# A change to a kernel

A Trainium2 kernel in raw Bass. Each change is traced through the code before it is run; then its result is given, and at the end why.

## The inputs

From the reference program:

~~~python
D_MODEL = 2048
BATCH = 1
SEQ = 256
DEPTH = 2
N_META = 16
N_A = DEPTH // 2
N_B = DEPTH - N_A
HG_KDIM = 128
HG_HEADS = D_MODEL // HG_KDIM
HG_FDIM = HG_HEADS * HG_KDIM
HG_VDIM = D_MODEL // HG_HEADS
CHUNK = 64
FOX_HEADS = 16
FOX_HDIM = D_MODEL // FOX_HEADS
Q_BLOCK = 128
EPS = 1e-6
MASK_VALUE = -1e30
DEPTH_2 = 1
HYENA_WIDTH = 1024
HYENA_ORDER = 2
HYENA_EMB = 33
HYENA_FILTER_HIDDEN = 64
HYENA_FAST_DECAY = 0.3
HYENA_SLOW_DECAY = 1.5
HYENA_TARGET = 1e-2
MLSTM_WIDTH = 1024
MLSTM_HEADS = 4
MLSTM_HEAD_DIM = MLSTM_WIDTH // MLSTM_HEADS
MLSTM_CHUNK = 128
N_MLSTM_GATES = 4 * MLSTM_HEADS
SHORT_CONV = 3
SHORT_CONV_CH = 3 * HYENA_WIDTH + 2 * MLSTM_WIDTH
IN_COLS = SHORT_CONV_CH + 2 * MLSTM_WIDTH + N_MLSTM_GATES + 2 * D_MODEL
FFN_HIDDEN = -(-8 * D_MODEL // (3 * 256)) * 256
RMS_EPS = 1e-6
_drawn_inputs = setup_inputs
def setup_inputs(seed=0):
    out = dict(first_inputs(seed))
    for name, value in second_inputs(seed + 1).items():
        if name != "x":
            out[name + "_2"] = value
    return out
def setup_inputs(seed=0):
    import zlib
    import numpy as np
    out = dict(_drawn_inputs(seed))
    spreads = {}
    factors = {'gamma_lb': 6.844,
     'a_norm': 3.129,
     'a_out_norm': 4.174,
     'kv_norm': 8.0,
     'fox_b_f': 4.451,
     'fox_k_norm': 8.0,
     'b_norm': 8.0,
     'b_q_norm': 8.0,
     'filt_freq1_2': 30.072,
     'filt_freq2_2': 30.968,
     'norm1_w_2': 8.0,
     'w_in_2': 3.483,
     'conv_w_2': 3.466,
     'conv_b_2': 64.0,
     'filt_w1_2': 3.624,
     'filt_b1_2': 4.386,
     'filt_w2_2': 3.616,
     'filt_b2_2': 8.0,
     'filt_w3_2': 3.584,
     'hyena_bias_2': 5.976,
     'mlstm_gate_bias_2': 64.0,
     'w_branch_a_2': 3.52,
     'w_branch_b_2': 64.0,
     'w_out_2': 3.473,
     'norm2_w_2': 64.0,
     'w_gate_up_2': 33.992,
     'w_down_2': 34.008}
    for name, (base, spread) in spreads.items():
        noise = np.random.default_rng([zlib.crc32(name.encode()), seed]).standard_normal(out[name].shape)
        drawn = base * np.exp(spread * noise) if base else spread * noise
        out[name] = jnp.asarray(drawn.astype(out[name].dtype))
    for name, factor in factors.items():
        out[name] = (out[name] * factor).astype(out[name].dtype)
    return out
~~~

## The kernel

This version passes the check below. Parts that the changes do not touch are left out, as marked.

~~~python
from contextlib import ExitStack
import numpy as np
import concourse.bass as bass
from concourse import mybir
F32 = mybir.dt.float32
F32R = mybir.dt.float32r
U32 = mybir.dt.uint32
ALU = mybir.AluOpType
ACT = mybir.ActivationFunctionType
X = mybir.AxisListType.X
P = 128
D = 2048
NT = D // P
META, SEQ = 16, 256
T = META + SEQ
HEADS = 16
HW = 1024
HT = HW // P
MH = 4
# ... lines 20 to 25 left out
RING = 4
CHUNK = 1024
# ... lines 28 to 33 stand in the diff
                  ("q_norm", NT), ("gamma0", NT), ("gamma1", NT), ("norm1", NT), ("norm2", NT),
                  ("norm_f", NT), ("hyena_bias", 2 * HT), ("conv_b", 40), ("conv_w", 120), ("b_f", 1),
# ... lines 36 to 47 left out
    def __init__(self, pairs, k_chunks, tok0, tokens, x_tile=0):
        self.c0, self.pairs, self.k_chunks = Product.chunks, pairs, k_chunks
        self.tok0, self.tokens, self.x_tile = tok0, tokens, x_tile
        self.use0 = list(Product.uses)
        self.full_rms = False
        self.shift = 0
# ... lines 54 to 65 left out
        self.c0, self.tok0, self.tokens = Product.chunks, tok0, tokens
        self.use0 = list(Product.uses)
        self.shift = 0
# ... lines 69 to 71 left out
    def __init__(self, n_tiles, tok0, tokens, per_tile=2):
        self.c0, self.n_tiles, self.tok0, self.tokens = Product.chunks, n_tiles, tok0, tokens
        self.per_tile = per_tile
        self.use0 = list(Product.uses)
        self.full_rms = False
        self.shift = 0
# ... lines 78 to 102 left out
        before = self.prologue + sum(a + b for a, b in self.fills[:i])
# ... lines 104 to 129 left out
def program(nc, stream, h_in, params, consts, masks_a, mask_fox, mask_ml, dft, windows, z_pos, w1, w2, w3, gain_f, out):
    prod = layout()
# ... lines 132 to 140 left out
    with ExitStack() as ctx:
        sems = {}
        def S(name):
            if name not in sems:
                sems[name] = ctx.enter_context(nc.semaphore(name))
            return sems[name]
        def sb(stack, name, shape, dt=F32):
            return stack.enter_context(nc.sbuf_tensor(name, shape, dt))
        raw = [sb(ctx, f"raw{i}", [P, CHUNK]) for i in range(RING)]
        hi = [sb(ctx, f"hi{i}", [P, CHUNK + 4 * STEP], F32R) for i in range(RING)]
        lo = [sb(ctx, f"lo{i}", [P, CHUNK + 4 * STEP], F32R) for i in range(RING)]
        H = sb(ctx, "H", [P, NT, T])
        par = sb(ctx, "par", [P, NPARAM])
        cst = sb(ctx, "cst", [P, 160])
        small = sb(ctx, "small", [P, 2, T])
        eps_t = sb(ctx, "eps_t", [P, 1])
# ... lines 157 to 162 stand in the diff
        PS = ctx.enter_context(nc.psum_tensor("PS", [P, 8, 512], F32))
        def pc(name, i, rows=slice(0, P)):
# ... lines 165 to 173 left out
        def one_hot(i):
            return cst[:, 128 + 15 - i:128 + 31 - i]
        def pick(i, rows):
            return cst[0:rows, i:i + 1].to_broadcast([rows, P])
        with ExitStack() as ph:
# ... lines 179 to 185 stand in the diff
            m_Y = sb(ph, "m_Y", [P, 2, 2 * P])
            m_F = sb(ph, "m_F", [P, 16])
            m_R = sb(ph, "m_R", [P, 2 * MH, 2])
# ... lines 189 to 195 stand in the diff
            f_gain = sb(ph, "f_gain", [P, D])
# ... lines 197 to 204 stand in the diff
            AV = sb(ph, "AV", [P, NT, T])
            AZ = sb(ph, "AZ", [P, 4, T])
# ... lines 207 to 211 left out
            AB = sb(ph, "AB", [P, NT, T])
# ... lines 213 to 215 left out
        with ExitStack() as ph:
# ... lines 217 to 221 left out
            F_row = sb(ph, "F_row", [HEADS, 6, T])
# ... lines 223 to 239 left out
        with ExitStack() as ph:
            MG = sb(ph, "MG", [P, 2 * NT, SEQ])
            HY = sb(ph, "HY", [P, 3 * HT, SEQ])
            MO = sb(ph, "MO", [P, HT, SEQ])
# ... lines 244 to 250 stand in the diff
            with ExitStack() as sub:
                w3_t = sb(sub, "w3_t", [P, 2, 512])
# ... lines 253 to 259 stand in the diff
            columns_mid = ((1, 2), (5, 6), (8, 9), (12, 13, 14))
            columns_last = (3, 7, 10, 15)
            columns_end = ((4,), (), (11,), ())
        with ExitStack() as ph:
            with ExitStack() as sub:
                g_scratch = sb(sub, "g_scratch", [P, NT, SEQ])
            g_hi_flat = sb(ph, "GH", [P, KICK + STEP + FT * SEQ], F32R)
# ... lines 267 to 295 stand in the diff
            return AZ[:, :, :] if g == 0 else AV[:, 4 * g - 4:4 * g, :]
        block = ctx.enter_context(nc.Block())
        for name in ("a_in", "a_out", "kv", "b_in", "b_out", "w2", "out2", "gate_up"):
# ... lines 299 to 308 left out
        hi_ready, lo_ready, chunk_used = S("hi_ready"), S("lo_ready"), S("chunk_used")
        bank_free = [S("bank_free0"), S("bank_free1")]
        def group_done(eng, q, p, gg):
            eng.wait_ge(chunk_used, q.index(p, gg, q.k_chunks - 1) + (RING + 1))
# ... lines 313 to 316 left out
        def bank_group(gg, n):
            return PS[:, 4 * gg:4 * gg + GROUP, 0:n]
        def follow(eng, q, chunk, before, parts, mid=lambda: None, at=2, early={}, late={}, ready=0, nth=2):
# ... lines 320 to 344 left out
        def _(sp):
# ... lines 346 to 350 left out
            sp.dma_start(par[:, 0:NT], params[:, 0:NT]).then_inc(S("params_landed"), 16)
            sp.dma_start(H[:, 0:2, :], h_in[:, 0:2, :]).then_inc(S("h_first"), 16)
            sp.dma_start(raw[0][:, 0:CHUNK // 2], stream[0, :, 0:CHUNK // 2]).then_inc(S("w_first"), 16)
            sp.dma_start(raw[0][:, CHUNK // 2:CHUNK], stream[0, :, CHUNK // 2:CHUNK]).then_inc(landed[0], 16)
# ... lines 355 to 365 left out
            with sp.Fori(1, n_chunks // RING) as r:
                for slot in range(RING):
                    sp.wait_ge(lo_ready, r * RING + (slot + 1))
# ... lines 369 to 378 left out
        def _(gp):
            gp.wait_ge(S("h_landed3"), 16)
            gp.dma_start(a_m[:, :, :], masks_a).then_inc(S("masks_a_landed"), 16)
            for h in range(HEADS):
# ... lines 383 to 385 left out
                gp.tensor_tensor(AB[:, h, :], AQ[:, h, :], AB[:, h, :], ALU.mult).then_inc(S("a_state_in"), 1)
            gp.wait_ge(S("xl_ready"), x_split["kv"])
# ... lines 388 to 393 left out
            gp.dma_start(ml_m[:, :, :, :], mask_ml).then_inc(S("mask_ml_landed"), 16)
# ... lines 395 to 397 left out
            gp.wait_ge(S("m_spread"), 2 * MH)
            gp.dma_start(dftm[:, :, :, :], dft).then_inc(S("dft_landed"), 16)
            def filter_bins(u):
                if u:
                    gp.wait_ge(S("y_prod"), u)
                for part in range(2):
                    gp.wait_ge(S("y_k"), 2 * u + part + 1)
                    even, odd = y_EO[:, part, 0, :], y_EO[:, part, 1, :]
                    gp.tensor_tensor(y_K[:, part, 0, :], even, odd, ALU.add).then_inc(S("y_bins"), 1)
                    gp.tensor_tensor(y_K[:, part, 1, :], even, odd, ALU.subtract).then_inc(S("y_bins"), 1)
# ... lines 408 to 417 left out
        def _(act):
            n_self = [0]
            def hi_part(flat, q, n, src):
                for dst, tiles in x_parts(flat, q, n):
                    ins = act.activation(dst, src[:, tiles, :], ACT.Copy)
                return ins
            def own(ins, name=None, count=None):
                if name is None:
                    n_self[0] += 1
                name, count = name or "act_own", count or n_self[0]
                ins.then_inc(S(name), 1)
                act.wait_ge(S(name), count)
            def chunk(q, p, gg, c):
# ... lines 431 to 441 stand in the diff
            def through(q, dst, p_first, func, name):
                def after(p, gg):
                    act.wait_ge(bank_free[gg], p + (q.use0[gg] + 2))
                    t = dst[:, bass.ds((p - p_first) * 8 + 4 * gg, 4), 0:q.tokens]
# ... lines 446 to 452 left out
            def input_piece(name, i, scratch, n, q, last_use):
                def do():
                    act.wait_ge(chunk_used, last_use(q))
                    act.wait_ge(S("xg_ready"), 16 * i + 4 * q + 4)
                    hi_part(x_hi_flat, q, n, scratch[:, 4 * q:4 * q + 4, 0:n])\
                        .then_inc(S("xh_ready"), 1)
# ... lines 459 to 473 left out
            def filter_sine(layer):
                act.wait_ge(S("f_arg"), layer + 1)
                own(act.activation(h2_sum[0:FILT, :] if layer else f_t[:, 1, :], f_t[:, 0, :], ACT.Sin), "f_sin", layer + 1)
                if layer:
                    back = slice(FILT, 2 * FILT)
                    act.activation(h2_dif[0:FILT, :], h2_sum[0:FILT, :], ACT.Copy).then_inc(S("h2_ready"), 1)
                    act.activation(h2_sum[back, 1:SEQ], h2_sum[0:FILT, 1:SEQ], ACT.Copy).then_inc(S("h2_ready"), 1)
                    act.activation(h2_dif[back, 1:SEQ], h2_sum[0:FILT, 1:SEQ], ACT.Copy, scale=-1.0).then_inc(S("h2_ready"), 1)
# ... lines 482 to 499 stand in the diff
                a_piece(3)()
# ... lines 501 to 522 left out
            def a_exps(h):
# ... lines 524 to 528 left out
                act.activation(AB[:, h, :], AB[:, h, :], ACT.Exp).then_inc(S("a_exp"), 1)
            def a_out_copy(h):
                act.wait_ge(S("a_o"), h + 1)
                act.activation(AF[:, h, :], PS[:, 7, 0:T], ACT.Square).then_inc(S("a_oe"), 1)
                act.activation(AQ[:, h, :], PS[:, 7, 0:T], ACT.Copy).then_inc(S("a_oe"), 1)
            def a_variance(h):
                act.wait_ge(S("a_osum"), h + 1)
                act.activation(AF[:, h, :], PS[:, 5, 0:T], ACT.Copy).then_inc(S("a_var"), 1)
            def a_silu(g):
                act.wait_ge(S("a_zout"), 4 * g + 4)
                act.activation(a_gates(g), a_gates(g), ACT.Silu).then_inc(S("a_gate"), 1)
            def a_inverse(g):
                act.wait_ge(S("a_var"), 4 * g + 4)
                v = AF[:, 4 * g:4 * g + 4, :]
                own(act.activation(v, v, ACT.Ln, bias=eps_t[:, :], scale=1.0 / P))
# ... lines 544 to 551 stand in the diff
                    tail()
                prep(q.c0 + k)
            act.wait_ge(S("a_summed"), HEADS)
            own(act.activation(dec[:, :, :], AB[:, :, 15::64], ACT.Exp), "a_decay", 1)
# ... lines 556 to 562 left out
            for i in range(HEADS):
# ... lines 564 to 569 left out
                act.activation(a_VT[s][:, 0:256], PS[:, 0, 128:384], ACT.Copy).then_inc(S("a_v"), 1)
                act.activation(a_VT[s][0:16, 256:384], PS[0:16, 0, 0:128], ACT.Copy).then_inc(S("a_v"), 1)
# ... lines 572 to 586 left out
            def a_first():
                act.wait_ge(chunk_used, prod["a_out"].c0 + RING - 1)
# ... lines 589 to 592 left out
            def a_rest():
# ... lines 594 to 596 left out
                act.wait_ge(chunk_used, prod["a_out"].c0 + RING)
# ... lines 598 to 606 left out
            def b_mid():
                act.wait_ge(S("f_abs"), 1)
                own(act.activation(F_row[:, 2, :], F_row[:, 1, :], ACT.Exp, scale=-1.0))
                act.activation(F_row[:, 3, :], F_row[:, 2, :], ACT.Ln, bias=ones[0:HEADS, 0:1]).then_inc(S("f_ln"), 1)
# ... lines 611 to 712 left out
            def silu_qk(p, gg):
                act.wait_ge(S("conv_step"), p * 24 + (12 * gg + 12))
                dst = QK[:, bass.ds((p - 3) * 8 + 4 * gg, 4), :]
# ... lines 716 to 817 left out
            def mixed_piece(k):
                act.wait_ge(S("mixed"), k + 1)
                act.wait_ge(chunk_used, prod["br_a" if k < 2 else "out2"].c0 + RING)
                hi_part(x_hi_flat, k, SEQ, MG[:, 4 * k:4 * k + 4, :])\
                    .then_inc(S("xh_ready"), 1)
# ... lines 823 to 832 left out
            def gate_up(p, gg):
                if gg == 0:
                    act.wait_ge(bank_free[0], p + (q.use0[0] + 2))
                    act.activation(g_s[:, :, :], g_s[:, :, :], ACT.Silu).then_inc(S("g_silu"), 1)
                else:
                    act.wait_ge(S("g_prod"), p + 1)
                    hi_part(g_hi_flat, p, SEQ, g_p[:, :, :]).then_inc(S("gh_ready"), 1)
# ... lines 840 to 867 left out
        def _(dve):
            n_self = [0]
            def own(ins, name=None, count=None):
                if name is None:
                    n_self[0] += 1
                name, count = name or "dve_own", count or n_self[0]
                ins.then_inc(S(name), 1)
                dve.wait_ge(S(name), count)
            def own_last(ins):
                n_self[0] += 1
                ins.then_inc(S("dve_own"), 1)
            def own_wait():
                dve.wait_ge(S("dve_own"), n_self[0])
            def chunk(q, p, gg, c):
# ... lines 882 to 907 stand in the diff
                    dve.tensor_scalar(scratch[:, t, 0:n], H[:, t, tok0:tok0 + n], pc(gain, t), None, ALU.mult)\
                        .then_inc(S("xg_ready"), 1)
            def residual(q, gain, scratch, tok0, n):
# ... lines 911 to 917 stand in the diff
                return after
            def input_piece(name, scratch, n, k):
                return lambda: lo_piece(name, k, scratch[:, 4 * k:4 * k + 4, 0:n], n)
            def input_pieces(name, i, gain, scratch, tok0, n, tail):
# ... lines 922 to 926 left out
                def fold(q):
                    dve.wait_ge(S("squares"), 4 * i + q + 1)
                    t = scratch[:, 0:4, 0:n]
                    own(dve.tensor_tensor(t, t, scratch[:, 4 * q:4 * q + 4, 0:n], ALU.add))
                def fold_rest():
                    fold(3)
                    t = scratch[:, 0:2, 0:n]
                    dve.tensor_tensor(t, t, scratch[:, 2:4, 0:n], ALU.add).then_inc(S("squares_folded"), 1)
# ... lines 935 to 942 stand in the diff
                lo_part(x_lo_flat, x_hi_flat, k, n, src).then_inc(S("xl_ready"), 1)
            def rms(i, n):
                dve.wait_ge(S("rms_ready"), i + 1)
                own(dve.reciprocal(small[:, 1, 0:n], small[:, 0, 0:n]))
            def split(name, src, n):
                for k in range(4):
                    lo_piece(name, k, src(k), n)
            dve.sem_inc(lo_ready, RING)
            dve.memset(small[:, 0, :], 0.0).then_inc(S("eps_set"), 1)
# ... lines 952 to 968 left out
            q = prod["a_in"]
            def a_gains(k):
                dve.wait_ge(S(f"h_landed{k}"), 16)
                gained(k, "a_norm", AB, 0, T)
            def a_rest(k):
                lo_piece("a_in", k, AB[:, 4 * k:4 * k + 4, :], T)
            def a_gain_pair(t0):
# ... lines 976 to 986 stand in the diff
                dve.wait_ge(chunk_used, 1)
                dve.wait_ge(S("first_act"), 1)
                first_lo(0).then_inc(S("first_dve"), 1)
                dve.wait_ge(S("first_act"), 2)
# ... lines 991 to 993 left out
                dve.wait_ge(hi_ready, 1)
                first_lo(1).then_inc(lo_ready, 1)
                dve.wait_ge(S("xh_ready"), 1)
# ... lines 997 to 1010 left out
            def a_first_sums():
# ... lines 1012 to 1014 left out
                dve.tensor_tensor(gam[:, 1, :], g0, gam[:, 0, :], ALU.subtract).then_inc(S("gam_diff"), 1)
                dve.tensor_tensor(gam[:, 2, :], g1, gam[:, 0, :], ALU.subtract).then_inc(S("gam_diff"), 1)
# ... lines 1017 to 1033 left out
            def forget(p, gg):
# ... lines 1035 to 1040 left out
                for h in hs:
                    dve.tensor_scalar(AF[:, h, :], AF[:, h, :], gam[:, 6, h:h + 1], gam[:, 5, h:h + 1],
                                      ALU.mult, ALU.add).then_inc(S("a_forget"), 1)
                dve.wait_ge(S("a_log"), quarter + 1)
                dve.tensor_scalar(AF[:, 4 * quarter:4 * quarter + 4, :], AF[:, 4 * quarter:4 * quarter + 4, :],
                                  -1.0, 1.0, ALU.mult, ALU.add).then_inc(S("a_keys"), 1)
# ... lines 1047 to 1050 left out
            def a_diffs(h):
# ... lines 1052 to 1059 left out
                dve.tensor_copy(w[:, 0, 0:META], AB[:, h, 0:META]).then_inc(S("a_diff"), 1)
                dve.tensor_tensor(w[:, 2, META:].rearrange("p (c t) -> p c t", c=4), last, chunks, ALU.subtract)\
                    .then_inc(S("a_diff"), 1)
                dve.tensor_tensor(w[:, 2, 0:META], AB[:, h, META - 1:META].to_broadcast([P, META]), AB[:, h, 0:META],
                                  ALU.subtract).then_inc(S("a_diff"), 1)
            def a_intra(h):
                w = a_W[h % 2]
                dve.wait_ge(S("a_exp"), 4 * (h + 1))
                dve.tensor_tensor(w[:, 0, :], AQ[:, h, :], w[:, 0, :], ALU.mult).then_inc(S("a_intra"), 1)
# ... lines 1069 to 1087 left out
            def a_states(h):
# ... lines 1089 to 1095 left out
                for c in range(1, 4):
                    ins = dve.scalar_tensor_tensor(out=ss[:, c, :], in0=ss[:, c - 1, :], scalar=dec[:, h, c:c + 1],
                                                   in1=PS[:, 6, 128 * c:128 * c + 128], op0=ALU.mult,
                                                   op1=ALU.add)
# ... lines 1100 to 1102 left out
                        ins.then_inc(S("a_state"), 1)
            def a_gate_out(tile):
# ... lines 1105 to 1112 stand in the diff
                    own_last(dve.scalar_tensor_tensor(out=AQ[:, h, :], in0=AQ[:, h, :], scalar=pc("a_out_norm", h),
                                                      in1=AF[:, h, :], op0=ALU.mult, op1=ALU.mult))
                own_wait()
                dve.wait_ge(S("a_gate"), g + 1)
                dst = AQ[:, 4 * g:4 * g + 4, :]
                dve.tensor_tensor(dst, dst, a_gates(g), ALU.mult).then_inc(S("a_gated"), 1)
            def a_split(g):
                lo_piece("a_out", g, AQ[:, 4 * g:4 * g + 4, :], T)
# ... lines 1121 to 1175 left out
            def b_input():
# ... lines 1177 to 1180 left out
                for k in (2, 3):
                    input_piece("b_in", BN, SEQ, k)()
# ... lines 1183 to 1188 stand in the diff
                                         op0=ALU.mult, op1=ALU.max).then_inc(S("f_abs"), 1)
                dve.tensor_scalar(b_gq[:, :], par[:, COLS["q_norm"]:COLS["q_norm"] + NT], float(P) ** -0.5, None, ALU.mult)\
                    .then_inc(S("b_gq"), 1)
            q = prod["b_in"]
            def b_mid():
                dve.wait_ge(S("f_ln"), 1)
                own(dve.scalar_tensor_tensor(out=F_row[:, 4, :], in0=F_row[:, 0, :], scalar=0.0, in1=F_row[:, 3, :],
                                             op0=ALU.min, op1=ALU.subtract))
# ... lines 1197 to 1199 left out
                for a, b in ((0, 144), (144, 416)):
# ... lines 1201 to 1203 left out
                    dve.tensor_copy(F_parts[32:32 + HEADS, a:b], F_row[:, 4, 0:b - a]).then_inc(S("f_parts"), 1)
# ... lines 1205 to 1226 left out
            def b_logits(h):
# ... lines 1228 to 1233 left out
                for i, (a, b) in enumerate(((0, 144), (144, 416))):
                    dve.scalar_tensor_tensor(out=b_L[s][:, a:b], in0=PS[:, 4, a:b],
                                             scalar=b_FQ[:, HEADS * i + h:HEADS * i + h + 1],
                                             in1=fox_m[:, a:b], op0=ALU.add, op1=ALU.add).then_inc(S("b_logit"), 1)
# ... lines 1238 to 1321 left out
            def conv(dst_tiles, tile0):
                rest = MG[:, 2 * NT - GROUP:2 * NT, :]
                def after(p, gg):
# ... lines 1325 to 1329 left out
                    def dst(j, a, b):
                        return dst_tiles[:, bass.ds(p * 8 + (4 * gg + j - tile0), 1), a:b].rearrange("p o t -> p (o t)")
                    def src(j, a, b):
                        return rest[:, j, a:b]
                    def col(name, j, k=0):
# ... lines 1335 to 1439 left out
            def hyena():
                def windowed(u):
                    if u % 2 == 0:
                        dve.wait_ge(S(f"window_landed{u // 2}"), 16)
                    for way, t in enumerate((y_SUM[:, :, :], y_FB[:, 0, :, :])):
# ... lines 1445 to 1447 left out
                        bank = filter_bank[u][way]
# ... lines 1449 to 1540 left out
            def branch_a(p, gg):
# ... lines 1542 to 1547 left out
                dve.tensor_tensor(a, a, b, ALU.add).then_inc(S("mixed"), 1)
# ... lines 1549 to 1568 left out
            rs = small[:, 1, 0:SEQ].unsqueeze(1).to_broadcast([P, GROUP, SEQ])
            def gate_up(p, gg):
                group_done(dve, q, p, gg)
                if gg == 0:
                    dve.tensor_tensor(g_s[:, :, :], bank_group(0, SEQ), rs, ALU.mult).then_inc(bank_free[0], 1)
                else:
                    dve.tensor_tensor(g_p[:, :, :], bank_group(1, SEQ), rs, ALU.mult).then_inc(bank_free[1], 1)
                    dve.wait_ge(bank_free[1], p + (q.use0[1] + 2))
# ... lines 1577 to 1608 left out
                own(final_scaled(1, 1024, 1536))
                final_last(1).then_inc(S("result_ready"), 1)
# ... lines 1611 to 1620 stand in the diff
                        pe.wait_ge(bank_free[gg], p + (q.use0[gg] + 1))
                        for c in range(q.k_chunks):
# ... lines 1623 to 1626 left out
                            else:
                                pe.wait_ge(lo_ready, q.index(p, gg, c) + (RING + 1))
                            for kk in range(2):
                                k = 2 * c + kk
                                x = q.x_tile + k
                                if very_first:
                                    if kk == 1:
                                        pe.wait_ge(lo_ready, RING + 1)
                                elif opening and first and gg == 0 and k == 2:
                                    pe.wait_ge(S("xl_ready"), 1)
                                elif first and gg == 0 and k % pieces[2] == 0:
# ... lines 1638 to 1647 stand in the diff
                if pieces is None:
                    pieces = ("xl_ready", q.x_ready, 4)
                pair(0, True)
                with pe.Fori(1, q.pairs) as p:
                    pair(p, False)
            def mini(m):
                pe.wait_ge(bank_free[0], m.use0[0] + 1)
                for c in range(2):
                    s = (m.c0 + c) % RING
                    pe.wait_ge(lo_ready, m.c0 + c + RING + 1)
# ... lines 1658 to 1665 stand in the diff
                k0 = q.c0 + chunk
                s = k0 % RING
                if kks.start == 0:
                    pe.wait_ge(lo_ready, k0 + RING + 1)
                for kk in kks:
                    k = 8 * c + kk
# ... lines 1672 to 1682 stand in the diff
                pe.wait_ge(S("consts_landed"), 16)
                pe.wait_ge(S("squares_summed"), 3)
# ... lines 1685 to 1687 left out
            def squares_sum(i, scratch, n):
                pe.wait_ge(bank_free[1], sums_after[i].use0[1] + 1)
# ... lines 1690 to 1693 left out
            def down_product(q):
                for g in range(4):
                    pe.wait_ge(bank_free[g // 2], q.use0[g // 2] + 1)
# ... lines 1697 to 1701 left out
                    for c in range(q.k_chunks):
                        s = q.slot(g % 2, c)
                        pe.wait_ge(lo_ready, q.index(g // 2, g % 2, c) + (RING + 1))
                        if g == 0 and c % 2 == 0:
                            pe.wait_ge(S("gl_ready"), c // 2 + 1)
                        for tb in range(2):
                            for kk in range(2):
# ... lines 1709 to 1715 stand in the diff
                                ins = pe.matmul(dst, x_hi, w_lo, start=False, stop=k == FT - 1)
                            if g == 3 and c == q.k_chunks - 1 and tb == 0:
# ... lines 1718 to 1720 left out
            pe.sem_inc(bank_free[0], 1)
            pe.sem_inc(bank_free[1], 1)
            def filter_layer_1():
                pe.wait_ge(S("mlp_landed"), 48)
                pe.wait_ge(bank_free[1], prod["b_in"].use0[1] + 1)
# ... lines 1726 to 1733 left out
            product(prod["a_in"], opening=True, between={6: squares_sum_first, 7: lambda: pe.wait_ge(S("rms_ready"), 1)})
# ... lines 1735 to 1791 left out
                        pe.wait_ge(S("a_zout"), tile - 1)
# ... lines 1793 to 1995 left out
            def y_spectrum(bank, m, src, bias=()):
                for k in range(2):
                    flat = bias if k == 0 else ()
# ... lines 1999 to 2002 left out
            def y_filters(u):
# ... lines 2004 to 2009 left out
                for way, h2 in enumerate((h2_sum, h2_dif)):
                    if u == 0 and way == 1:
                        pe.wait_ge(S("m_fw"), 2 * MH)
# ... lines 2013 to 2015 left out
            def y_filter_cosines(u):
                pe.wait_ge(S("y_windowed"), 2 * u + 1 if u else 2)
                at = HT * (u % 2) + 4 * (u // 2)
                y_spectrum(4, cos_f, y_SUM, [pc("hyena_bias", at + j) for j in range(4)]).then_inc(S("y_spec"), 1)
# ... lines 2020 to 2042 left out
            def branch_column(f):
# ... lines 2044 to 2047 left out
                pe.wait_ge(lo_ready, q.c0 + f + (RING + 1))
                for k in range(HT):
# ... lines 2050 to 2057 stand in the diff
                if u == 3:
                    pe.wait_ge(S("y_k"), 2 * u + 2)
                for j in (2 * part, 2 * part + 1):
                    for a in range(2):
                        col = SEQ * (j % 2) + 128 * a
# ... lines 2063 to 2071 left out
            pe.wait_ge(S("m_out"), MH)
# ... lines 2073 to 2092 left out
            pe.wait_ge(S("branch_b"), NT)
# ... lines 2094 to 2097 left out
def tiles(w):
# ... lines 2099 to 2103 left out
def mini_tiles(w, places):
    wide = np.zeros((D, P), w.dtype)
    wide[:, places] = w
    return wide.reshape(2, 8, P, P).transpose(0, 2, 1, 3).reshape(2, P, CHUNK)
def constants():
# ... lines 2109 to 2124 left out
    for st in range(2):
        src = 128 * st + np.arange(P)[:, None]
# ... lines 2127 to 2188 left out
~~~

## The check

Each version is built for the chip and then run in the instruction-level simulator with its race detector on. The run must end, and the outputs must be finite and agree with the reference within bounds. A version can fail by a data race, a semaphore race, a deadlock, NaN or inf, wrong values, a read of memory that it has not written, or a refusal by the build. The simulator fills memory that was never written with NaN and refuses most reads of bytes that still belong to an earlier tile.

## Change 1, to the kernel above

~~~diff
--- before.py
+++ after.py
@@ -28,6 +28,7 @@
 STEP = 16
 KICK = 2 * STEP
 GROUP = 4
+PITCH = 320
 COLS = {}
 _n = 0
 for _name, _w in (("a_norm", NT), ("a_out_norm", NT), ("kv_norm", NT), ("k_norm", NT), ("b_norm", NT),
@@ -157,6 +158,7 @@
         ident_r = sb(ctx, "ident_r", [P, HEADS], F32R)
         h2_sum = sb(ctx, "h2_sum", [P, SEQ])
         h2_dif = sb(ctx, "h2_dif", [P, SEQ])
+        meta_t = h2_dif[:, 0:GROUP * META].rearrange("p (j t) -> p j t", j=GROUP)
         ident = cst[:, 0:128]
         ones = cst[:, 143:144]
         all_ones = ones.to_broadcast([P, P])
@@ -179,7 +181,8 @@
             sb(ph, "m_pad0", [P, 1072])
             m_VT = sb(ph, "m_VT", [P, 2, MH, 2 * P + 1])
             m_P = [sb(ph, f"m_P{s}", [P, 2, SEQ]) for s in range(2)]
-            sb(ph, "m_pad1", [P, 1336])
+            ml_m = sb(ph, "ml_m", [P, 2, 2, SEQ])
+            sb(ph, "m_pad1", [P, 1080])
             m_NM = [sb(ph, f"m_NM{s}", [P, 2, SEQ]) for s in range(2)]
             m_W = [sb(ph, f"m_W{s}", [P, 2, SEQ]) for s in range(2)]
             m_FW = sb(ph, "m_FW", [P, 2, 2 * P])
@@ -189,7 +192,9 @@
         with ExitStack() as ph:
             sb(ph, "y_pad0", [P, 2096])
             y_FB = sb(ph, "y_FB", [P, 2, 2, 512])
-            sb(ph, "y_pad1", [P, 2368])
+            sb(ph, "y_pad1", [P, 8])
+            y_SUM = sb(ph, "y_SUM", [P, 2, 512])
+            sb(ph, "y_pad2", [P, 2104])
             y_K = sb(ph, "y_K", [P, 2, 2, 512])
         with ExitStack() as ph:
             f_y = sb(ph, "f_y", [P, 2, D])
@@ -197,8 +202,8 @@
             f_sq = sb(ph, "f_sq", [P, 2, 512])
             f_part = sb(ph, "f_part", [P, 2, 4])
             f_rs = sb(ph, "f_rs", [P, 4, 2])
-        x_hi_flat = sb(ctx, "XH", [P, NT * T + 4 * STEP], F32R)
-        x_lo_flat = sb(ctx, "XL", [P, NT * T + 4 * STEP], F32R)
+        x_hi_flat = sb(ctx, "XH", [P, 2 * STEP + KICK + NT * PITCH], F32R)
+        x_lo_flat = sb(ctx, "XL", [P, 2 * STEP + KICK + NT * SEQ], F32R)
         with ExitStack() as ph:
             AQ = sb(ph, "AQ", [P, NT, T])
             AF = sb(ph, "AF", [P, NT, T])
@@ -244,7 +249,6 @@
             with ExitStack() as sub:
                 MV = sb(sub, "MV", [P, HT, SEQ])
                 QK = sb(sub, "QK", [P, 2 * HT, SEQ])
-                ml_m = sb(sub, "ml_m", [P, 2, 2, SEQ])
                 dftm = sb(sub, "dftm", [P, 4, 2, P])
                 y_P = sb(sub, "y_P", [P, 2, 2, SEQ])
                 m_C = sb(sub, "m_C", [P, 16])
@@ -253,7 +257,6 @@
                 y_win = sb(sub, "y_win", [P, 2, 512])
                 y_EO = sb(sub, "y_EO", [P, 2, 2, 512])
                 y_T = sb(sub, "y_T", [P, 2, 2, 512])
-                y_SUM = sb(sub, "y_SUM", [P, 2, 512])
                 MR = sb(sub, "MR", [P, 2, 4, SEQ])
             y_U = y_T[:, 0, :, :]
             filter_bank = ((0, 4), (4, 6), (4, 6), (4, 6))
@@ -267,29 +270,25 @@
             g_lo_flat = sb(ph, "GL", [P, STEP + KICK + STEP + FT * SEQ], F32R)[:, STEP:]
             g_s = sb(ph, "g_s", [P, GROUP, SEQ])
             g_p = sb(ph, "g_p", [P, GROUP, SEQ])
-        WIDE = 3 * STEP
-        wide = [range(prod[n].c0, prod[n].c0 + 2 * prod[n].pairs * prod[n].k_chunks) for n in ("a_in", "a_out", "kv")]
-        def halves(buf, s, tokens, shift=0):
-            if tokens != T:
-                return buf[s][:, shift:shift + CHUNK].rearrange("p (h n) -> p h n", h=2)
-            at = 2 * STEP * (s % 2)
-            return buf[s][:, at:at + CHUNK + 2 * STEP].rearrange("p (h n) -> p h n", h=2)[:, :, 0:CHUNK // 2]
+        def halves(buf, s, shift=0):
+            return buf[s][:, shift:shift + CHUNK].rearrange("p (h n) -> p h n", h=2)
         def raw_halves(s):
             return raw[s][:, :].rearrange("p (h n) -> p h n", h=2)
-        def tokens_of(k):
-            return T if any(k in r for r in wide) else SEQ
         def x_tile(flat, k, n):
-            at = WIDE + k * T if n == T else KICK + (STEP + k * SEQ if k else 0)
+            at = KICK + (STEP + k * (SEQ if n == SEQ else PITCH) if k else 0)
             return flat[:, at:at + n]
         def x_piece(flat, q, n):
-            if n == T:
-                return flat[:, WIDE + 4 * q * T:WIDE + 4 * (q + 1) * T].rearrange("p (k t) -> p k t", t=T)
-            return flat[:, bass.ds(q * (4 * SEQ) + (KICK + STEP), 4 * SEQ)].rearrange("p (k t) -> p k t", t=SEQ)
+            pitch = SEQ if n == SEQ else PITCH
+            return flat[:, bass.ds(q * (4 * pitch) + (KICK + STEP), 4 * pitch)]\
+                .rearrange("p (k t) -> p k t", t=pitch)[:, :, 0:n]
         def x_parts(flat, q, n):
             whole = x_piece(flat, q, n)
-            if n == T or not isinstance(q, int) or q > 0:
+            if not isinstance(q, int) or q > 0:
                 return [(whole, slice(0, 4))]
             return [(x_tile(flat, 0, n).unsqueeze(1), slice(0, 1)), (whole[:, 1:4, :], slice(1, 4))]
+        def x_first(flat, n):
+            pitch = STEP + (SEQ if n == SEQ else PITCH)
+            return flat[:, KICK:KICK + 2 * pitch].rearrange("p (k t) -> p k t", t=pitch)[:, :, 0:n]
         def a_gate(tile):
             return AZ[:, tile, :] if tile < 4 else AV[:, tile - 4, :]
         def a_gates(g):
@@ -431,11 +430,11 @@
                 s = q.slot(gg, c)
                 act.wait_ge(landed[s], q.landings(p, gg, c) * 16)
                 act.wait_ge(chunk_used, q.index(p, gg, c) + 1)
-                act.activation(halves(hi, s, q.tokens, q.shift), raw_halves(s), ACT.Copy).then_inc(hi_ready, 1)
+                act.activation(halves(hi, s, q.shift), raw_halves(s), ACT.Copy).then_inc(hi_ready, 1)
             def prep(k):
                 act.wait_ge(landed[k % RING], 16 * (k // RING + 1))
                 act.wait_ge(chunk_used, k + 1)
-                act.activation(halves(hi, k % RING, tokens_of(k)), raw_halves(k % RING), ACT.Copy).then_inc(hi_ready, 1)
+                act.activation(halves(hi, k % RING), raw_halves(k % RING), ACT.Copy).then_inc(hi_ready, 1)
             def mini(m):
                 for c in range(2):
                     prep(m.c0 + c)
@@ -482,18 +481,18 @@
             def a_piece(k):
                 def do():
                     act.wait_ge(S("xg_ready"), 4 * k + 4)
-                    act.activation(x_piece(x_hi_flat, k, T), AB[:, 4 * k:4 * k + 4, :], ACT.Copy).then_inc(S("xh_ready"), 1)
+                    hi_part(x_hi_flat, k, T, AB[:, 4 * k:4 * k + 4, :]).then_inc(S("xh_ready"), 1)
                 return do
             def a_square(k):
                 return lambda: squares(k, AV, 0, T)
             def a_opening():
                 act.wait_ge(S("w_first"), 16)
                 act.wait_ge(chunk_used, 1)
-                act.activation(halves(hi, 0, T)[:, 0, :], raw_halves(0)[:, 0, :], ACT.Copy).then_inc(S("first_act"), 1)
+                act.activation(halves(hi, 0)[:, 0, :], raw_halves(0)[:, 0, :], ACT.Copy).then_inc(S("first_act"), 1)
                 act.wait_ge(S("xg_ready"), 2)
-                act.activation(x_piece(x_hi_flat, 0, T)[:, 0:2, :], AB[:, 0:2, :], ACT.Copy).then_inc(S("first_act"), 1)
+                act.activation(x_first(x_hi_flat, T), AB[:, 0:2, :], ACT.Copy).then_inc(S("first_act"), 1)
                 act.wait_ge(landed[0], 16)
-                act.activation(halves(hi, 0, T)[:, 1, :], raw_halves(0)[:, 1, :], ACT.Copy).then_inc(hi_ready, 1)
+                act.activation(halves(hi, 0)[:, 1, :], raw_halves(0)[:, 1, :], ACT.Copy).then_inc(hi_ready, 1)
                 act.wait_ge(S("xg_ready"), 4)
                 act.activation(x_piece(x_hi_flat, 0, T)[:, 2:4, :], AB[:, 2:4, :], ACT.Copy).then_inc(S("xh_ready"), 1)
             def a_seventh():
@@ -544,8 +543,7 @@
                 act.activation(v, v, ACT.Exp, scale=-0.5).then_inc(S("a_inv"), 1)
             def a_split(g):
                 act.wait_ge(S("a_gated"), g + 1)
-                act.activation(x_piece(x_hi_flat, g, T), AQ[:, 4 * g:4 * g + 4, :], ACT.Copy)\
-                    .then_inc(S("xh_ready"), 1)
+                hi_part(x_hi_flat, g, T, AQ[:, 4 * g:4 * g + 4, :]).then_inc(S("xh_ready"), 1)
             q = prod["a_z"]
             for k in range(RING):
                 if k == RING - 1:
@@ -882,26 +880,35 @@
                 s = q.slot(gg, c)
                 dve.wait_ge(hi_ready, q.index(p, gg, c) + 1)
                 dve.wait_ge(chunk_used, q.index(p, gg, c) + 1)
-                dve.tensor_tensor(halves(lo, s, q.tokens, q.shift), raw_halves(s),
-                                  halves(hi, s, q.tokens, q.shift).bitcast(F32), ALU.subtract)\
+                dve.tensor_tensor(halves(lo, s, q.shift), raw_halves(s),
+                                  halves(hi, s, q.shift).bitcast(F32), ALU.subtract)\
                     .then_inc(lo_ready, 1)
             def prep(k):
                 dve.wait_ge(hi_ready, k + 1)
                 dve.wait_ge(chunk_used, k + 1)
-                dve.tensor_tensor(halves(lo, k % RING, tokens_of(k)), raw_halves(k % RING),
-                                  halves(hi, k % RING, tokens_of(k)).bitcast(F32), ALU.subtract).then_inc(lo_ready, 1)
+                dve.tensor_tensor(halves(lo, k % RING), raw_halves(k % RING),
+                                  halves(hi, k % RING).bitcast(F32), ALU.subtract).then_inc(lo_ready, 1)
             def mini(m):
                 for c in range(2):
                     prep(m.c0 + c)
             def nothing(p, gg):
                 pass
+            def meta_added(n, dst, rest):
+                own(dve.tensor_tensor(meta_t[:, 0:n, :], rest, small[:, 1, 0:META].unsqueeze(1).to_broadcast([P, n, META]),
+                                      ALU.mult))
+                return dve.tensor_tensor(dst, dst, meta_t[:, 0:n, :], ALU.add)
             def scaled(q, dst, p_first):
                 def after(p, gg):
                     group_done(dve, q, p, gg)
                     rs = small[:, 1, T - q.tokens:T] if q.full_rms else small[:, 1, 0:q.tokens]
-                    dve.tensor_tensor(dst[:, bass.ds((p - p_first) * 8 + 4 * gg, 4), 0:q.tokens],
-                                      bank_group(gg, q.tokens), rs.unsqueeze(1).to_broadcast([P, GROUP, q.tokens]),
-                                      ALU.mult).then_inc(bank_free[gg], 1)
+                    at = dst[:, bass.ds((p - p_first) * 8 + 4 * gg, 4), 0:q.tokens]
+                    ins = dve.tensor_tensor(at, bank_group(gg, q.tokens), rs.unsqueeze(1).to_broadcast([P, GROUP, q.tokens]),
+                                            ALU.mult)
+                    if q.tokens == T:
+                        own_last(ins)
+                        dve.wait_ge(bank_free[1 - gg], p + (q.use0[1 - gg] + 1 + gg))
+                        ins = meta_added(GROUP, at[:, :, 0:META], PS[:, 4 * gg:4 * gg + GROUP, T:T + META])
+                    ins.then_inc(bank_free[gg], 1)
                 return after
             def gained(k, gain, scratch, tok0, n):
                 for t in range(4 * k, 4 * k + 4):
@@ -911,7 +918,12 @@
                 def after(p, gg):
                     group_done(dve, q, p, gg)
                     dst = H[:, p * 8 + 4 * gg:p * 8 + 4 * gg + 4, T - q.tokens:T]
-                    dve.tensor_tensor(dst, dst, bank_group(gg, q.tokens), ALU.add).then_inc(bank_free[gg], 1)
+                    ins = dve.tensor_tensor(dst, dst, bank_group(gg, q.tokens), ALU.add)
+                    if q.tokens == T:
+                        own(ins)
+                        ins = dve.tensor_tensor(dst[:, :, 0:META], dst[:, :, 0:META],
+                                                PS[:, 4 * gg:4 * gg + GROUP, T:T + META], ALU.add)
+                    ins.then_inc(bank_free[gg], 1)
                     dve.wait_ge(bank_free[gg], p + (q.use0[gg] + 2))
                     if (p, gg) != (1, 1):
                         gained(2 * p + gg, gain, scratch, tok0, n)
@@ -935,8 +947,11 @@
                 return {5: pieces[0], 7: pieces[1]}, {2: pieces[2], 5: lambda: fold(1), 6: lambda: fold(2),
                                                       7: fold_rest}, last
             def lo_part(lo_flat, hi_flat, q, n, src):
-                for (dst, tiles), (part, _) in zip(x_parts(lo_flat, q, n), x_parts(hi_flat, q, n)):
-                    ins = dve.tensor_tensor(dst, src[:, tiles, :], part.bitcast(F32), ALU.subtract)
+                if n == T:
+                    for part, tiles in x_parts(hi_flat, q, T + META):
+                        dve.tensor_tensor(part[:, :, T:], src[:, tiles, 0:META], part[:, :, 0:META].bitcast(F32), ALU.subtract)
+                for (dst, tiles), (part, _) in zip(x_parts(lo_flat, q, SEQ), x_parts(hi_flat, q, n)):
+                    ins = dve.tensor_tensor(dst, src[:, tiles, n - SEQ:], part[:, :, n - SEQ:].bitcast(F32), ALU.subtract)
                 return ins
             def lo_piece(name, k, src, n):
                 dve.wait_ge(S("xh_ready"), piece0[name] + k + 1)
@@ -976,11 +991,14 @@
                 for t in (t0, t0 + 1):
                     dve.tensor_scalar(AB[:, t, :], H[:, t, :], pc("a_norm", t), None, ALU.mult).then_inc(S("xg_ready"), 1)
             def first_lo(kk):
-                return dve.tensor_tensor(halves(lo, 0, T)[:, kk, :], raw_halves(0)[:, kk, :],
-                                         halves(hi, 0, T)[:, kk, :].bitcast(F32), ALU.subtract)
+                return dve.tensor_tensor(halves(lo, 0)[:, kk, :], raw_halves(0)[:, kk, :],
+                                         halves(hi, 0)[:, kk, :].bitcast(F32), ALU.subtract)
             def first_x_lo(t0):
-                return dve.tensor_tensor(x_piece(x_lo_flat, 0, T)[:, t0:t0 + 2, :], AB[:, t0:t0 + 2, :],
-                                         x_piece(x_hi_flat, 0, T)[:, t0:t0 + 2, :].bitcast(F32), ALU.subtract)
+                hi_at, lo_at, rest_at = ((x_first(flat, n) if t0 == 0 else x_piece(flat, 0, n)[:, 2:4, :])
+                                         for flat, n in ((x_hi_flat, T), (x_lo_flat, SEQ), (x_hi_flat, T + META)))
+                src = AB[:, t0:t0 + 2, :]
+                dve.tensor_tensor(rest_at[:, :, T:], src[:, :, 0:META], hi_at[:, :, 0:META].bitcast(F32), ALU.subtract)
+                return dve.tensor_tensor(lo_at, src[:, :, META:], hi_at[:, :, META:].bitcast(F32), ALU.subtract)
             def a_opening():
                 dve.wait_ge(S("h_first"), 16)
                 a_gain_pair(0)
@@ -1105,8 +1123,13 @@
                 dve.wait_ge(chunk_used, q.done(tile))
                 if tile >= 4:
                     dve.wait_ge(S("a_vt"), tile - 3)
-                dve.tensor_tensor(a_gate(tile), PS[:, 1 + 2 * (tile % 2), 0:T], small[:, 1, 0:T], ALU.mult)\
-                    .then_inc(S("a_zout"), 1)
+                bank = 1 + 2 * (tile % 2)
+                own_last(dve.tensor_tensor(a_gate(tile), PS[:, bank, 0:T], small[:, 1, 0:T], ALU.mult))
+                if tile:
+                    dve.wait_ge(S("a_zout"), tile)
+                else:
+                    dve.wait_ge(bank_free[1], q.use0[1] + 1)
+                meta_added(1, a_gate(tile)[:, 0:META].unsqueeze(1), PS[:, bank:bank + 1, T:T + META]).then_inc(S("a_zout"), 1)
             def a_finish(g):
                 dve.wait_ge(S("a_inv"), g + 1)
                 for h in range(4 * g, 4 * g + 4):
@@ -1183,6 +1206,8 @@
                 prep(q.c0 + 3)
                 dve.wait_ge(chunk_used, q.c0 + RING)
                 own(dve.tensor_tensor(F_row[:, 0, :], PS[0:HEADS, 0, 0:T], small[0:HEADS, 1, :], ALU.mult))
+                own(dve.tensor_tensor(F_row[:, 1, 0:META], PS[0:HEADS, 0, T:T + META], small[0:HEADS, 1, 0:META], ALU.mult))
+                own(dve.tensor_tensor(F_row[:, 0, 0:META], F_row[:, 0, 0:META], F_row[:, 1, 0:META], ALU.add))
                 dve.sem_inc(bank_free[0], 1)
                 own(dve.tensor_scalar(F_row[:, 0, :], F_row[:, 0, :], pc("b_f", 0, slice(0, HEADS)), None, ALU.add))
                 dve.scalar_tensor_tensor(out=F_row[:, 1, :], in0=F_row[:, 0, :], scalar=-1.0, in1=F_row[:, 0, :],
@@ -1611,10 +1636,12 @@
             follow(dve, prod["down"], chunk, tail_gu, [(2, final_gain)])()
         @block.tensor
         def _(pe):
-            def passes(bank, n, w_hi, w_lo, x_hi, x_lo, start, stop):
-                pe.matmul(PS[:, bank, 0:n], w_hi, x_hi, start=start, stop=False)
-                pe.matmul(PS[:, bank, 0:n], w_hi, x_lo, start=False, stop=False)
-                return pe.matmul(PS[:, bank, 0:n], w_lo, x_hi, start=False, stop=stop)
+            def passes(bank, col0, n, w_hi, w_lo, k, start, stop, xh=x_hi_flat, xl=x_lo_flat):
+                own = col0 + n - SEQ
+                wide = n + (META if n == T else 0)
+                pe.matmul(PS[:, bank, col0:col0 + wide], w_hi, x_tile(xh, k, wide), start=start, stop=False)
+                pe.matmul(PS[:, bank, own:col0 + n], w_hi, x_tile(xl, k, SEQ), start=False, stop=False)
+                return pe.matmul(PS[:, bank, col0:col0 + n], w_lo, x_tile(xh, k, n), start=False, stop=stop)
             def product(q, xh=x_hi_flat, xl=x_lo_flat, between={}, pieces=None, opening=False):
                 def pair(p, first):
                     for gg in range(2):
@@ -1638,10 +1665,8 @@
                                     pe.wait_ge(S(pieces[0]), pieces[1] + k // pieces[2] + 1)
                                 for j in range(GROUP):
                                     col = slice(128 * j, 128 * j + 128)
-                                    ins = passes(4 * gg + j, q.tokens, halves(hi, s, q.tokens)[:, kk, col],
-                                                 halves(lo, s, q.tokens)[:, kk, col],
-                                                 x_tile(xh, x, q.tokens), x_tile(xl, x, q.tokens),
-                                                 k == 0, k == 2 * q.k_chunks - 1)
+                                    ins = passes(4 * gg + j, 0, q.tokens, halves(hi, s)[:, kk, col], halves(lo, s)[:, kk, col],
+                                                 x, k == 0, k == 2 * q.k_chunks - 1, xh, xl)
                             ins.then_inc(chunk_used, 1)
                             if first and gg == 0 and c in between:
                                 between[c]()
@@ -1658,8 +1683,7 @@
                     for kk in range(8):
                         k = 8 * c + kk
                         col = slice(128 * kk, 128 * kk + 128)
-                        ins = passes(0, m.tokens, hi[s][:, col], lo[s][:, col], x_tile(x_hi_flat, k, m.tokens),
-                                     x_tile(x_lo_flat, k, m.tokens), k == 0, k == NT - 1)
+                        ins = passes(0, 0, m.tokens, hi[s][:, col], lo[s][:, col], k, k == 0, k == NT - 1)
                     ins.then_inc(chunk_used, 1)
             def columns(q, chunk, bank, col0, kks=range(8), pieces=None):
                 tile, c = chunk // 2, chunk % 2
@@ -1672,11 +1696,7 @@
                     if pieces is not None and k % 4 == 0:
                         pe.wait_ge(S("xl_ready"), pieces + k // 4 + 1)
                     col = slice(128 * kk, 128 * kk + 128)
-                    dst = PS[:, bank, col0:col0 + q.tokens]
-                    x_hi, x_lo = x_tile(x_hi_flat, k, q.tokens), x_tile(x_lo_flat, k, q.tokens)
-                    pe.matmul(dst, hi[s][:, col], x_hi, start=k == 0, stop=False)
-                    pe.matmul(dst, hi[s][:, col], x_lo, start=False, stop=False)
-                    ins = pe.matmul(dst, lo[s][:, col], x_hi, start=False, stop=k == NT - 1)
+                    ins = passes(bank, col0, q.tokens, hi[s][:, col], lo[s][:, col], k, k == 0, k == NT - 1)
                 if kks.stop == 8:
                     ins.then_inc(chunk_used, 1)
             def squares_sum_first():
@@ -1709,7 +1729,7 @@
                                 k = 2 * c + kk
                                 x_hi, x_lo = (x_tile(flat, k, SEQ)[:, 128 * tb:128 * tb + 128]
                                               for flat in (g_hi_flat, g_lo_flat))
-                                w_hi, w_lo = halves(hi, s, SEQ, q.shift)[:, kk, :], halves(lo, s, SEQ, q.shift)[:, kk, :]
+                                w_hi, w_lo = halves(hi, s, q.shift)[:, kk, :], halves(lo, s, q.shift)[:, kk, :]
                                 dst = PS[:, 2 * g + tb, :]
                                 pe.matmul(dst, x_hi, w_hi, start=False, stop=False)
                                 pe.matmul(dst, x_lo, w_hi, start=False, stop=False)
@@ -2050,8 +2070,7 @@
                     if f == 0 and k % 4 == 0:
                         pe.wait_ge(S("xl_ready"), q.x_ready + k // 4 + 1)
                     col = slice(128 * k, 128 * k + 128)
-                    ins = passes(f % 2, SEQ, hi[s][:, col], lo[s][:, col], x_tile(x_hi_flat, k, SEQ),
-                                 x_tile(x_lo_flat, k, SEQ), k == 0, k == HT - 1)
+                    ins = passes(f % 2, 0, SEQ, hi[s][:, col], lo[s][:, col], k, k == 0, k == HT - 1)
                 ins.then_inc(chunk_used, 1)
             def y_back(u, part):
                 pe.wait_ge(S("y_spectrum"), 2 * (2 * u + part) + 2)
~~~

### Trace

1. Hunks in order.
- `PITCH = 320`; `meta_t` aliases `h2_dif[:, 0:64]`.
- `ml_m` moves into the m_ overlay and `y_SUM` into the y_ overlay; pads change.
- XH becomes 5184 elements, XL 4160.
- `halves` loses `tokens`; `x_tile`, `x_piece`, `x_parts` use pitch 320 for n != SEQ; `x_first` is new.
- ACT: `chunk`, `prep`, `a_piece`, `a_opening`, `a_split` follow the new layout.
- DVE: `meta_added`; `scaled`, `residual`, `a_gate_out`, `lo_part`, `first_x_lo` and the F_row block add PSUM columns 272:288.
- PE: `passes` takes `k` and `col0` and issues widths 288, 256, 272; callers follow.

2. XH bounds. `at = KICK + (STEP + k * PITCH if k else 0)`. Tile 0 is 32..320, tile 1 starts at 368, tile 15 at 4848 and ends at 5136 with width 288. `x_piece` q=3 covers 3888..5168. All are below 5184. XL: tile 15 is 3888..4144, below 4160.

3. `x_first`. XH pitch 336: starts 32 and 368, equal to `x_tile` 0 and 1. XL pitch 272: starts 32 and 304, equal to 32 and 48+256. For n = 288 the pitch is still 336. Tiles 2 and 3 come from `x_piece(...)[:, 2:4, :]`, at 688 and 1008 in XH, which matches.

4. Who writes the 16 extra columns of each XH tile? `part[:, :, T:]` in `lo_part`, and `rest_at[:, :, T:]` in `first_x_lo`, both on DVE before the instruction that raises `xl_ready` (or, for the first pair, presumably `first_dve`; that line is left out). The VectorE queue is strict FIFO, and the old `lo_part` also had two writes under one increment for q = 0. PE waits on `xl_ready` before each later piece. The write is also after the `xh_ready` wait, so it inherits ACT's wait for the old readers.

5. Arithmetic. The first pass writes columns 0:288: 0:272 get w_hi*x_hi and 272:288 get w_hi*x_lo for meta tokens. The second writes `own:col0+n` = 16:272 with XL's 256 tokens. The third adds w_lo*x_hi on 0:272. For n = SEQ, `own = col0` and `wide = n`, as before. The Trainium skill's PSUM page says the start matmul clears the bank's bits and sets those of its columns; here it covers all 288, so later passes accumulate. 288 fits the 512 of a bank.

6. Sums on DVE. `scaled` stores columns 0:272 times rs, then adds 272:288 times `small[:, 1, 0:META]` into 0:16. `residual` adds unscaled. The gate and F_row do the same as `scaled`. Each multiply has one PSUM input and one SBUF input, which is legal. F_row row 1 is scratch, overwritten later by the absolute value, and every step there is in `own`.

7. Reuse of `meta_t`: can a new multiply overwrite it before the previous add has read it? gg=0, p=0: waits `bank_free[1]` at use0[1]+1. gg=1, p=0: waits `bank_free[0]` at use0[0]+2, raised by the previous final add. gg=0, p=1: `bank_free[1]` at use0[1]+2. a_in, p=0: value 1, given by `pe.sem_inc`. Each was raised earlier, so nothing hangs. `a_gate_out` tile 0 waits `bank_free[1]`; tile 7 waits `a_zout` 7. Closed.

8. RAW on `at`: `own_last` counts the first multiply, and `own` in `meta_added` waits for a count that includes it. This holds if p is unrolled. Would a Fori in `follow` break it? `n_self` is a Python number and a loop body is emitted once, so later trips would pass the wait early. `conv` uses counts such as `p * 24`, so some parts appear to be loops. `residual` slices with plain p and tests `(p, gg) != (1, 1)`, so two-pair products are unrolled. The body of `follow` is left out, as are the parts lists of a_in and kv. Open.

9. PSUM release. `bank_free` now rides on an add that does not read PSUM for `scaled`; the PSUM-reading multiply was waited on by `own` first. `residual`'s second add reads PSUM itself. PE for a_z waits `a_zout` at `tile - 1`, raised by the last add of tile-2 on the same bank.

10. `h2_dif` alias. ACT fills it in `filter_sine(1)`. PE's `filter_layer_1` waits `bank_free[1]` at `prod["b_in"].use0[1] + 1`, which is after kv's last meta add. So the writes are ordered. But ACT writes back rows only in 1:SEQ; column 0 of rows 64..127 comes from a line left out. If that clear is in the opening, `meta_t` would overwrite it with small correction products. Where the clear sits is not shown. Open.

11. Overlays. XH starts where the m_ and y_ stacks start. `m_VT` 1072..3128, `m_P` to 4152, `ml_m` 4152..5176, pad to 6256 = 5184+1072, the same place in XL as before (5488 = 4416+1072). `y_FB` 2096..4144, `y_SUM` 4152..5176, `y_K` 7280 = 5184+2096. The SEQ layout in XH ends at 4144, so `ml_m` and `y_SUM` sit in its unused tail. T-layout tiles 12 to 15 reach past 4152, up to 5136, so the mask DMA must follow the last T product; its wait stands among lines left out, but its old place lay 22528 elements beyond XL, in space that earlier phases use, which points to a late wait. `y_SUM` over `ml_m`: the first window pass follows the mLSTM mask use; filter way 1 of u=0 waits `m_fw` at 2*MH. The exact readers of `ml_m` are left out.

12. T to SEQ transition of XH. SEQ piece 1 ends at 2096 and touches T tiles up to 6; formerly up to 7. Piece 0 touches up to tile 3, as before. The releases by `last_use` therefore remain sufficient.

13. `halves`. 1024 contiguous columns; mini and a_z already used this. Shift remains for down in chunk and `down_product`. The writer in `prep` and readers `hi[s][:, col]` agree.

14. Space. XH+XL grow by 512 elements (2 KiB); both subs of the MG phase lose 1024. The A phase total cannot be formed.

15. Weighing. The layout, sums, PSUM flags and handshakes close. The riskiest new access is the write and reuse of `meta_t`, closed by `dve.wait_ge(bank_free[1 - gg], p + (q.use0[1 - gg] + 1 + gg))` and by the b_in wait of `filter_layer_1`. What remains is the Python count of `own` if `follow` loops (a race) and the cleared column of `h2_dif` (wrong values), neither shown by printed lines. The forecast is a pass.

Verdict before the run: it passes the check (chance of passing: 66 in 100).

### Result

The version read memory that it had not written, or went out of bounds.

~~~text
RuntimeError: Attempt to read data for sbuf tensor MG (id: 96) accessed memory that's potentially conflicting with
  - m_R (line 149, 
~~~

## Trying a fix

The message, cut after "line 149,", says that a read of MG (id 96) touches bytes shared with m_R; line 149 belongs to m_R's entry. XH and XL now take 5184 + 4160 = 9344 elements, and MG likely starts there. Behind `m_pad1`, m_NM starts at 6256, m_W at 7280, m_FW at 8304, m_Y at 8816, m_F at 9328 and m_R at 9344, so m_R covers MG's first 16 elements. Before, it ended at 8592 of 8832. The longer pad line set this off. Shortening that pad alone would pull m_NM into XL's piece 0, which ends at 6256. A repair must find m_R 16 elements outside every x tile: 5176..5192 is XH's tail and XL's unused lead. y_K ends at 9328, so the y_ stack fits.

~~~diff
--- before.py
+++ after.py
@@ -183,5 +183,6 @@
             m_P = [sb(ph, f"m_P{s}", [P, 2, SEQ]) for s in range(2)]
             ml_m = sb(ph, "ml_m", [P, 2, 2, SEQ])
-            sb(ph, "m_pad1", [P, 1080])
+            m_R = sb(ph, "m_R", [P, 2 * MH, 2])
+            sb(ph, "m_pad1", [P, 1064])
             m_NM = [sb(ph, f"m_NM{s}", [P, 2, SEQ]) for s in range(2)]
             m_W = [sb(ph, f"m_W{s}", [P, 2, SEQ]) for s in range(2)]
@@ -189,5 +190,4 @@
             m_Y = sb(ph, "m_Y", [P, 2, 2 * P])
             m_F = sb(ph, "m_F", [P, 16])
-            m_R = sb(ph, "m_R", [P, 2 * MH, 2])
         with ExitStack() as ph:
             sb(ph, "y_pad0", [P, 2096])
~~~

m_R takes 16 elements and the pad gives up 16, so m_NM stays at 6256 and m_F ends at 9344, exactly the end of XL. No total grows. The XH tiles end at 5168 and XL's first tile starts at 5216, so m_R at 5176..5192 meets neither, nor y_SUM. What remains is a left-out access to XL's lead, and the questions on h2_dif's first column and on the counts of `own`, which the first fault may have hidden. A pass is likelier than not. Chance of passing: 77 in 100.

The patched version passed the check.

The run confirms that `m_R` fits at 5176..5192 with no total grown; the patched version was not run on a chip. It cures the fault and gives up nothing. "The longer pad line" is false: `m_pad1` shrank from 1336 to 1080, while `ml_m` and pad together take 2104. "A repair must find" is too strict: an `XL` longer by 16 elements would also move MG clear of `m_R`, if the space allows. "The XH tiles end at 5168" is loose: tile 15 ends at 5136, and 5168 is the end of its pitch slot. "XL's unused lead" rests on the printed `x_tile`; left-out lines were not seen. The printed y_ stack needs no mending.

## Why change 1 failed

The deciding rule comes from the code's allocation order and the simulator's refusal to read bytes owned by another tile: a stack laid over XH and XL must end within their sum, unless the buffer behind them is not in use while the bytes past the end are. Before the change the m_ stack had 240 columns to spare. The change moved `m_NM` on by 768 columns while XH and XL together grew by 512.

A chip would have the same overlap: the refused read implies that `m_R` owned the bytes, so columns 0:16 of MG's tile 0 would likely return `m_R` values (not run).

The trace in hindsight. Step 11 went wrong. It formed "pad to 6256 = 5184+1072", found that `m_NM` began at the same offset in XL as before, and stopped. An unchanged start in XL does not mean an unchanged fit, since XL itself had shrunk from 4416 to 4160 columns. The printed buffers from `m_NM` on add 3104, and no step added them.

Step 1 is also wrong to list `lo_part` and `first_x_lo` among the code that adds PSUM columns 272:288: both subtract SBUF operands and write the extra columns of the XH tiles, as step 4 says. This did not cause the fault. Step 14 set the 512 columns of growth against the MG phase and never against the overlay. Step 15 then counted the layout as closed, although no end of the m_ stack had been formed. The y_ stack, also left without an end in the trace, does fit.

The doubts left open in steps 8 and 10, the `own` count and the `h2_dif` alias, concern lines that the patched version keeps, and its run reported no fault there.

To carry over. When buffers are laid over others by an ExitStack that closes before the real buffers are allocated, sum each overlay stack to its last buffer against the new total of the buffers beneath it, especially when one of those shrinks or a pad changes. Where a stack runs past that total, the bytes past it must not be in use by another buffer at the same time.
